# A change to a kernel

A Trainium2 kernel in raw Bass. Each change is traced through the code before it is run; then its result is given, and at the end why.

## The inputs

From the reference program:

~~~python
D_MODEL = 1024
BATCH = 1
SEQ = 512
DEPTH = 2
MLA_HEADS = 8
MLA_NOPE = 64
MLA_ROPE = 32
MLA_V = 64
Q_LORA = 384
KV_LORA = 256
MLA_WIDTH = MLA_HEADS * MLA_V
DIL_PAIRS = ((128, 1), (512, 4), (2048, 16))
DIL_GROUPS = 3
DIL_HEADS = 8
DIL_HD = 64
DIL_WIDTH = DIL_HEADS * DIL_HD
ROT_DIM = DIL_HD // 4
MIX_WIDTH = MLA_WIDTH + DIL_WIDTH
ROPE_THETA = 500000.0
Q_BLOCK = 128
EPS = 1e-6
IN_SPLITS = (Q_LORA, KV_LORA, MLA_ROPE, MLA_WIDTH, 3 * DIL_GROUPS * DIL_WIDTH, DIL_WIDTH)
IN_WIDTH = Q_LORA + KV_LORA + MLA_ROPE + MLA_WIDTH + 3 * DIL_GROUPS * DIL_WIDTH + DIL_WIDTH
GRID_W = 64
CTX_LEN = 256
N_Q_HEADS = 8
N_KV_HEADS = 2
HEAD_DIM = 64
Q_PER_KV = N_Q_HEADS // N_KV_HEADS
ATTN_WIDTH = N_Q_HEADS * HEAD_DIM
KV_WIDTH = N_KV_HEADS * HEAD_DIM
ROPE_THETA_2 = 10000.0
POOL_WINDOWS = (2, 4, 8, 16)
POOL_GROUP = 128
POOL_WIDTH = POOL_GROUP * len(POOL_WINDOWS)
SG_GROUPS = 4
SG_GROUP_WIDTH = 128
SG_CHUNK = 128
SG_WIDTH = SG_GROUPS * SG_GROUP_WIDTH
CONV_K = 3
def setup_inputs(seed=0):
    out = dict(first_inputs(seed))
    for name, value in second_inputs(seed + 1).items():
        if name != "x":
            out[name + "_2"] = value
    return out
def setup_inputs(seed=0):
    import zlib
    import numpy as np
    out = dict(_drawn_inputs(seed))
    spreads = {}
    factors = {'norm_g': 8.0,
     'q_norm_g': 8.0,
     'kv_norm_g': 8.0,
     'ctx_2': 5.451,
     'q_gain_2': 8.0,
     'k_gain_2': 8.0,
     'sg_gain_2': 4.651,
     'router_g_b_2': 20.897,
     'router_e_b_2': 22.484,
     'sg_b_2': 3.356}
    for name, (base, spread) in spreads.items():
        noise = np.random.default_rng([zlib.crc32(name.encode()), seed]).standard_normal(out[name].shape)
        drawn = base * np.exp(spread * noise) if base else spread * noise
        out[name] = __import__('jax').numpy.asarray(drawn.astype(out[name].dtype))
    for name, factor in factors.items():
        out[name] = (out[name] * factor).astype(out[name].dtype)
    return out
~~~

## The kernel

This version passes the check below. Parts that the changes do not touch are left out, as marked.

~~~python
import concourse.bass as bass
import numpy as np
from concourse import mybir
from contextlib import ExitStack
F32 = mybir.dt.float32
BF16 = mybir.dt.bfloat16
I32 = mybir.dt.int32
ALU = mybir.AluOpType
ACT = mybir.ActivationFunctionType
AX = mybir.AxisListType
ds = bass.ds
P = 128
S, D = 512, 1024
NT, KD = S // P, D // P
DEPTH = 2
EPS = 1e-6
Q_LORA, KV_LORA, ROPE_M = 384, 256, 32
# ... lines 18 to 29 left out
MODW = 6 * D
MCH = 256
# ... lines 32 to 42 left out
X_AT, XN_AT, W_AT, ARENA_AT = 0, 4096, 8192, 32768
POOL_WORDS = 46176
def first_block(nc, d, keep, stack, sems):
    ident, prmT, gB, mT, ones, eps = (keep[n] for n in ("ident", "prmT", "gB", "mT", "ones", "eps"))
    psA, psT, psSO = (keep[n] for n in ("psA", "psT", "psSO"))
    psS, psO = psSO[:, 0:3, :].rearrange("p a n -> p (a n)"), psSO[:, 3, :]
    def sb(name, shape, dt=F32):
        return stack.enter_context(nc.sbuf_tensor(name, shape, dt))
    def sem(name):
        return sems.enter_context(nc.semaphore(name))
    pool_mem = keep["pool_mem"]
# ... lines 54 to 69 left out
    mixT = by(at(ARENA_AT + 1120, 4096), KD)
# ... lines 71 to 181 left out
    QK_SLOT = (((1, 0, 1, 2), (2, 0, 2, 2), (1, 0, 1, 3)), ((2, 0, 2, 3), (1, 0, 1, 4), (2, 0, 2, 4)),
               ((1, 0, 1, 5), (1, 2048, 3, 1), (2, 0, 2, 5)), ((1, 0, 1, 6), (1, 2048, 3, 2), (2, 0, 2, 6)))
    engines = {}
# ... lines 185 to 189 left out
    if True:
        @on("sync")
        def _(sp):
            def load(slot, src, n):
                sp.dma_start(ring[slot][:, 0:n], src).then_inc(w_loaded[slot], 16)
            def gate_cols(src):
                sp.dma_start(ring[0][:, 3072:4096], src).then_inc(gw_loaded, 16)
            def queries_keys(L, hp, g):
                slot, at, loaded, _ = QK_SLOT[hp][g]
                sp.dma_start(ring[slot][:, at:at + 2048], d["w_qk"][L, hp, g]).then_inc(w_loaded[loaded], 16)
# ... lines 200 to 293 left out
            sp.dma_start(fg, d["final_g"].partition_broadcast(P)).then_inc(fg_loaded, 16)
# ... lines 295 to 303 left out
            for i, col in enumerate(GATE_COL):
                sp.dma_start(wm_flat[:, D * i:D * i + D], d["macc"][:, col:col + D]).then_inc(gates_loaded, 16)
# ... lines 306 to 311 left out
        def _(pool):
# ... lines 313 to 335 left out
            pairs = MODW // (2 * MCH)
# ... lines 337 to 344 left out
            pool.dma_start(ys, qtab[:].rearrange("p (o h) n -> p o (h n)", o=1).to_broadcast(list(ys.shape))).then_inc(ys_filled, 16)
            pool.wait_ge(ys_filled, 16)
        @on("tensor")
        def _(pe):
# ... lines 349 to 382 left out
            def project_qk(L, hp, g, c):
                slot, at, loaded, count = QK_SLOT[hp][g]
# ... lines 385 to 387 left out
            def project_v(L, hp, t):
                slot, count = (0, 2 + hp) if hp else (2, 1)
                pe.wait_ge(w_loaded[slot], 16 * (LOADS[slot] * L + count))
# ... lines 391 to 432 left out
            def dil_scores(L, hp, t):
# ... lines 434 to 442 left out
                score(1, 1024, 0, slice(0, S)).then_inc(s_ready, 1)
# ... lines 444 to 446 left out
            def dil_values(L, hp, t):
# ... lines 448 to 453 left out
                chunks = []
# ... lines 455 to 586 left out
        def _(act):
# ... lines 588 to 609 left out
            def latent_out(L, c, t):
                col, cols, normed = ((0, 384, Q_LORA), (384, 288, KV_LORA))[c]
# ... lines 612 to 615 left out
                nc.scalar.activation(cTP[:, t, col:col + cols], bank[:, 0:cols], ACT.Copy).then_inc(pa_copied[n % 2], 1)
# ... lines 617 to 709 left out
        def _(dve):
# ... lines 711 to 736 left out
            def hT_half(L, t):
# ... lines 738 to 740 left out
                nc.vector.tensor_tensor(hT[:, 4:KD, tile(t)], psT[:, 1, :].rearrange("p (k n) -> p k n", k=4),
                                        gain.to_broadcast([P, 4, P]), ALU.mult).then_inc(turned_copied[1], 1)
# ... lines 743 to 749 left out
            def rotated(hp, g, c):
# ... lines 751 to 754 left out
                nc.vector.tensor_tensor(out, out, swapped[:], ALU.add).then_inc(qk_roped, 1)
# ... lines 756 to 767 left out
            def gated_out(L, k, gate, n):
                dve.wait_ge(o_ready, 2 * (8 * L + k + 1))
                dve.wait_ge(*copied_of(PA * L + n))
                nc.vector.tensor_tensor(spread(mixT[:, k, :], L), by_tile(psO), by_tile(gate), ALU.mult).then_inc(o_copied, 1)
# ... lines 772 to 774 left out
            def fold_columns():
# ... lines 776 to 778 left out
                for c in range(4):
                    for b in range(4):
                        own, here = slice(32 * b, 32 * b + 32), slice(32 * c, 32 * c + 32)
# ... lines 782 to 807 left out
            for L in range(DEPTH):
# ... lines 809 to 862 left out
                for hp in range(4):
                    for t in range(NT):
                        m = 16 + 4 * hp + t
                        dve.wait_ge(s_ready, 2 * (STEPS * L + m) + 2)
                        for h in range(2):
# ... lines 868 to 871 left out
                            dve.sem_inc(negm_ready, 1)
                        if t == 0 and hp == 0:
                            gated_out(L, 3, gate_a[:, 1, :], PA_MLA[3] + 2)
                        elif t == 0:
                            dve.wait_ge(o_ready, 2 * (8 * L + 4 + hp))
                            nc.vector.tensor_copy(spread(mixT[:, 3 + hp, :], L), by_tile(psO)).then_inc(o_copied, 1)
# ... lines 878 to 903 left out
                def added(t, half):
# ... lines 905 to 907 left out
                    nc.vector.tensor_tensor(piece, piece, psA[:, half, :], ALU.add).then_inc(pa_copied[half], 1)
# ... lines 909 to 950 left out
EXPERTS, EG, D_EXP = 16, 4, 256
EXP_BUFS = 4
TOP = 2
CHUNKS = (TOP * S + EXPERTS * (P - 1)) // P
THR = CHUNKS + 1
def second_block(nc, d, keep, stack, sems):
    ident, prmT, gB, mT, ones, eps = (keep[n] for n in ("ident", "prmT", "gB", "mT", "ones", "eps"))
    psA, psT, psSO = (keep[n] for n in ("psA", "psT", "psSO"))
    psS, psO = psSO[:, 0:2, :], psSO[:, 2:4, :]
    def sb(name, shape, dt=F32):
        return stack.enter_context(nc.sbuf_tensor(name, shape, dt))
    def sem(name):
        return sems.enter_context(nc.semaphore(name))
    pool_mem = keep["pool_mem"]
# ... lines 965 to 969 left out
    mixT = flat_mix.rearrange("p (k n) -> p k n", k=KD)
    flat_aT = pool_mem[:, W_AT + 20480:W_AT + 24576]
    aT = flat_aT.rearrange("p (k n) -> p k n", k=KD)
    arena = pool_mem[:, ARENA_AT:ARENA_AT + 13408]
    def part(at, *shape):
        n = 1
        for s in shape:
            n *= s
        v = arena[:, at:at + n]
        if len(shape) == 2:
            return v.rearrange("p (a b) -> p a b", a=shape[0])
        if len(shape) == 3:
            return v.rearrange("p (a b c) -> p a b c", a=shape[0], b=shape[1])
        return v
# ... lines 984 to 1001 left out
    zc = part(10240, 4, S + 2)
    sgw, sggain = part(12296, 4, P), part(12808, 512)
    xg, xgT, ysb = part(0, 2, D), part(2048, 2, KD, P), part(4096, 2, D)
    ygat = part(0, TOP, NT, D)
    sg, hid, hidT = part(8192, 2, D_EXP), part(8704, 2, D_EXP), part(9216, 2, D_EXP)
    tab_at = 9728
    tri, low16, iota = part(tab_at, P), part(tab_at + P, EXPERTS, EXPERTS), part(tab_at + P + 256, P)
    thr, tokid = part(tab_at + 2 * P + 256, THR), part(tab_at + 2 * P + 256 + THR, TOP * NT)
    cno = part(tab_at + 2 * P + 264 + THR, THR)
# ... lines 1011 to 1017 stand in the diff
    selsum = part(tmp_at + 400 + 16 * THR, NT + 1, EXPERTS)
    nch, incl, excl = part(tmp_at + 272, EXPERTS), part(tmp_at + 288, EXPERTS), part(tmp_at + 304, EXPERTS)
    slot, ge_sum = part(tmp_at + 320, TOP * NT), part(tmp_at + 328, TOP * NT)
# ... lines 1021 to 1035 stand in the diff
    rtw = sb("rtw", [P, DEPTH, KD, EG + EXPERTS])
    rtb = sb("rtb", [P, DEPTH, EG + EXPERTS])
    poolw = sb("poolw", [P, 4, P])
# ... lines 1039 to 1047 left out
    gmax = sb("gmax", [P, NT])
# ... lines 1049 to 1051 left out
    ehot = sb("ehot", [P, 2, NT, EG])
    esel = sb("esel", [P, NT, EG])
# ... lines 1054 to 1057 left out
    idx = sb("idx", [P, CHUNKS + 3], I32)
# ... lines 1059 to 1061 left out
    waited = keep["waited"]
# ... lines 1063 to 1066 left out
    sgw_loaded = sem("sgw_loaded")
    counts_loaded = sem("counts_loaded")
    wo_loaded = [sem(f"wo_loaded{i}") for i in range(2)]
# ... lines 1070 to 1075 left out
    a_ready = sem("a_ready")
# ... lines 1077 to 1091 left out
    r_ready = sem("r_ready")
    r_exp = sem("r_exp")
    r_exps = sem("r_exps")
    mt_loaded = sem("mt_loaded")
    xs_stored = sem("xs_stored")
    sel_ready = sem("sel_ready")
    cnt_ready = sem("cnt_ready")
# ... lines 1099 to 1104 stand in the diff
            return [[sem(f"{name}{l}_{b}") for b in range(n)] for l in range(DEPTH)]
        return [sem(f"{name}{l}") for l in range(DEPTH)]
    exp_loaded = per_layer("exp_loaded", EXP_BUFS)
# ... lines 1108 to 1132 left out
    A_KV, A_CTX, A_POOL, A_PY, A_ODD, A_S = 4, 8, 10, 14, 18, 38
    def chunks(eng):
        return eng.value_load(plan[0:1, CHUNKS + 3:], min_val=EXPERTS, max_val=CHUNKS)
    def rows(ap):
        return ap.rearrange("a p k n -> p (a k) n")
    keep.update(w_q=w_q, w_kv=w_kv, w_p=w_p, cx=cx, mbrow=mbrow)
    engines = {}
# ... lines 1140 to 1156 left out
    def mean_square(act, i, src, junk, done):
        nc.scalar.activation(junk, src, ACT.Square, accum_out=ss2[:, i:i + 1])
        act.drain()
        nc.scalar.activation(rms2[:, i:i + 1], ss2[:, i:i + 1], ACT.Sqrt, scale=1.0 / D, bias=eps[:]).then_inc(done, 1)
# ... lines 1161 to 1188 left out
    keep.update(turn_tile=turn_rows_of, square_tile=square_tile, square_context=square_context, modulated_low=modulated_low,
                modulated_high=modulated_high, norm_residual=norm_residual)
    if True:
        @on("sync")
        def _(sp):
            sp.wait_ge(xf_ready, NT)
            sp.dma_start(rope2[:], d["rope_2"]).then_inc(tab_loaded, 16)
            for i, n in enumerate(("q_gain", "k_gain")):
                sp.dma_start(gains[:, i, :], d[n].partition_broadcast(P)).then_inc(tab_loaded, 16)
            for l in range(DEPTH):
                sp.dma_start(rtw[:, l], d["router_w"][l].rearrange("(k p) n -> p k n", p=P)).then_inc(tab_loaded, 16)
                sp.dma_start(rtb[:, l, :], d["router_b"][l].partition_broadcast(P)).then_inc(tab_loaded, 16)
            sp.dma_start(poolw[:], d["pool_w"].rearrange("g c d -> c g d")).then_inc(tab_loaded, 16)
# ... lines 1202 to 1225 stand in the diff
                    for b in range(EXP_BUFS):
                        c = EXP_BUFS * i + b
# ... lines 1228 to 1236 stand in the diff
            sp.wait_ge(moe_done, 1)
            sp.dma_start(wslot(4096 * ODD_SLOT[0]), w_i[:, :, 0:512]).then_inc(wodd_loaded[ODD_SLOT[0]], 16)
            for t in range(NT):
                sp.wait_ge(yg_loaded[t], 32)
            for c in range(1, 4):
                sp.dma_start(wslot(4096 * ODD_SLOT[c]), w_i[:, :, 512 * c:512 * c + 512]).then_inc(wodd_loaded[ODD_SLOT[c]], 16)
# ... lines 1243 to 1248 stand in the diff
                sp.wait_ge(h_ready, NT + t + 1)
                sp.dma_start(d["out"][t * P:(t + 1) * P, :], h[:, t, :]).then_inc(stored, 16)
            sp.wait_ge(stored, 16 * NT)
        @on("gpsimd")
        def _(pool):
# ... lines 1254 to 1257 left out
            for g, w in enumerate(POOL_W):
# ... lines 1259 to 1269 left out
                nc.gpsimd.tensor_tensor(pbuf[:, g, PAD:PAD + S], sums[:, b, 0:S], pbuf[:, g, PAD:PAD + S],
                                        ALU.subtract).then_inc(pooled, 1)
            def experts(l):
                def gather(c, b):
                    nc.gpsimd.tensor_copy(idx1[:, b:b + 1], idx[:, ds(c, 1)]).then_inc(idx_moved[l], 1)
                    pool.wait_ge(idx_moved[l], c - 1)
# ... lines 1276 to 1287 stand in the diff
                        with pool.If(c + 2 < n):
                            pool.wait_ge(xt_ready[l][1], c + 1)
                            pool.sem_inc(waited, 1)
                            gather(c + 2, b)
                pool.wait_ge(y_stored[l], 16 * n + 16)
                pool.sem_inc(waited, 1)
                for t in range(NT):
                    for i in range(TOP):
# ... lines 1296 to 1304 left out
        def _(pe):
            def turn(n, blocks):
                turn_blocks(pe, n, blocks)
            def fill(n, width, pairs):
                if n >= 2:
                    pe.wait_ge(a_copied, n - 1)
                for i, (lhs, rhs) in enumerate(pairs):
                    m = nc.tensor.matmul(psA[:, n % 2, 0:width], lhs, rhs, start=(i == 0), stop=(i == len(pairs) - 1))
# ... lines 1313 to 1324 stand in the diff
                for t in range(NT):
                    for half, (w, wait) in enumerate(halves):
                        n = 2 * t + half
                        if n >= 2:
                            pe.wait_ge(y2_added, 8 * l + n - 1)
                        for k in range(KD):
                            m = nc.tensor.matmul(psA[:, half, :], mixT[:, k, tile(t)], w[:, k, :],
                                                 start=(k == 0), stop=(k == KD - 1))
                        m.then_inc(y2_ready, 1)
                    if t >= 1:
# ... lines 1335 to 1342 stand in the diff
                pe.wait_ge(sel_ready, l + 1)
                flat_sum = selsum.rearrange("p t e -> p (t e)")
                every = (NT + 1) * EXPERTS
                for s in range(NT + 1):
                    at = s * EXPERTS
# ... lines 1348 to 1356 stand in the diff
                    pe.wait_ge(xg_loaded[l][b], 16 * use)
                    for half in range(2):
                        if not first:
# ... lines 1360 to 1371 left out
                def turn_hidden(c, b):
                    pe.wait_ge(hid_ready[l], c + 1)
                    for k in range(2):
                        m = nc.tensor.transpose(psS[:, b, tile(k)], hid[:, b, tile(k)], ident[:])
                    m.then_inc(ht_ready[l], 1)
                def down(c, b, w):
                    pe.wait_ge(ht_copied[l], c + 1)
                    for half in range(2):
                        pe.wait_ge(yc_copied[l], 2 * c + half + 1)
                        for k in range(2):
                            m = nc.tensor.matmul(psO[:, half, :], hidT[:, b, tile(k)],
# ... lines 1383 to 1390 stand in the diff
                with pe.Fori(0, (CHUNKS + 1) // EXP_BUFS) as i:
                    for w in range(EXP_BUFS):
                        c, b = EXP_BUFS * i + w, w % 2
# ... lines 1394 to 1406 left out
                pe.sem_inc(moe_done, 1)
# ... lines 1408 to 1446 left out
            pe.wait_ge(a_copied, A_PY)
# ... lines 1448 to 1490 left out
            pe.wait_ge(tab_loaded, 16 * 8)
            for g in range(4):
                pe.wait_ge(pooled, g + 1)
                fill(A_PY + g, S, [(poolw[:, g, :], pbuf[:, g, PAD:PAD + S])])
            pe.wait_ge(o2_copied, 4)
            pe.wait_ge(a_copied, A_ODD)
            out_product(0, ((wslot(12288), lambda: pe.wait_ge(wo_loaded[0], 16)),
                            (wslot(0), lambda: pe.wait_ge(wo_loaded[1], 16))))
            experts(0)
            def project_u(t):
                pe.wait_ge(t_copied, T_ODD + 2 * t + 2)
                fill(A_ODD + t, 512, [(aT[:, k, tile(t)], wslot(4096 * ODD_SLOT[0])[:, k, :]) for k in range(KD)])
            turn_tile(T_ODD, N_ODD, 0)
# ... lines 1504 to 1510 left out
            pe.wait_ge(sgw_loaded, 32)
# ... lines 1512 to 1514 left out
            for c, slot in enumerate(ODD_SLOT):
                if c == 0:
                    continue
                pe.wait_ge(wodd_loaded[slot], 32 if c == 4 else 16)
# ... lines 1519 to 1527 left out
            for t in range(NT):
# ... lines 1529 to 1532 left out
                m.then_inc(a_ready, 1)
# ... lines 1534 to 1539 left out
            out_product(1, ((wslot(0), lambda: pe.wait_ge(wodd_loaded[0], 32)),
                            (wslot(4096), lambda: pe.wait_ge(wodd_loaded[1], 32))))
            experts(1)
        @on("scalar")
        def _(act):
            def copy_out(n, out, src, func=ACT.Copy, **kw):
                act.wait_ge(a_ready, n + 1)
# ... lines 1547 to 1550 left out
            def experts(l, mul, shift):
# ... lines 1552 to 1572 left out
                act.sem_inc(y_stored[l], 16)
                act.wait_ge(plan_ready, l + 1)
# ... lines 1575 to 1591 left out
            for n in range(NT + CT):
                bank = psA[:, n % 2, :]
                act.wait_ge(a_ready, A_KV + n + 1)
# ... lines 1595 to 1598 left out
            act.sem_inc(n_rms, CT)
# ... lines 1600 to 1627 left out
            def values_out(j):
                act.wait_ge(o2_ready, NT * j + NT)
                nc.scalar.activation(mixT[:, j, :], psO[:, j % 2, :], ACT.Copy).then_inc(o2_copied, 1)
# ... lines 1631 to 1651 left out
            for t in range(NT):
                act.wait_ge(a_ready, A_ODD + 4 + t + 1)
# ... lines 1654 to 1665 left out
            for t in range(NT):
                act.wait_ge(a_ready, A_S + t + 1)
# ... lines 1668 to 1673 left out
        def _(dve):
            def modulated(first, out, width, mul, shift):
                for k in range(KD):
                    dve.wait_ge(t_ready, first + k + 1)
                    nc.vector.tensor_scalar(out[:, k, :], psT[:, (first + k) % 2, 0:width], amul[:, mul, k:k + 1],
                                            mT[:, shift + k:shift + k + 1], ALU.mult, ALU.add).then_inc(t_copied, 1)
# ... lines 1680 to 1682 left out
            def col(x, n=EG):
                return x.rearrange("p (t o) -> p t o", o=1).to_broadcast([P, NT, n])
            def add_output(l, mul, shift, lows):
                for t in range(NT):
                    for half in range(2):
# ... lines 1688 to 1692 left out
                        nc.vector.tensor_tensor(piece, piece, tmp, ALU.add).then_inc(y2_added, 1)
# ... lines 1694 to 1697 left out
            def first_hot(hot):
                nc.vector.tensor_tensor(prio_hot, hot, first4.rearrange("p (o n) -> p o n", o=1).to_broadcast([P, NT, EG]), ALU.mult)
                dve.drain()
                nc.vector.tensor_reduce(left[:], prio_hot, AX.X, ALU.max)
                dve.drain()
                nc.vector.tensor_tensor(hot, prio_hot, col(left[:]), ALU.is_equal)
# ... lines 1704 to 1709 stand in the diff
                dve.drain()
                nc.vector.tensor_reduce(gmax[:], lg[:, :, 0:EG], AX.X, ALU.max)
                dve.drain()
                nc.vector.tensor_tensor(ghot[:], lg[:, :, 0:EG], col(gmax[:]), ALU.is_equal)
                nc.vector.tensor_tensor(gexp[:], lg[:, :, 0:EG], col(gmax[:]), ALU.subtract).then_inc(r_exp, 1)
                dve.drain()
                first_hot(ghot[:])
                e4 = lg[:, :, EG:].rearrange("p t (g e) -> p t g e", g=EG)
                g4 = ghot[:, :, :].rearrange("p t (g o) -> p t g o", o=1).to_broadcast([P, NT, EG, EG])
                nc.vector.tensor_tensor(prod[:], e4, g4, ALU.mult)
# ... lines 1720 to 1746 stand in the diff
                    nc.vector.tensor_tensor(ehot[:, i], ehot[:, i], eexp[:], ALU.mult)
                dve.drain()
                nc.vector.tensor_reduce(wts[:], ehot[:], AX.X, ALU.add)
                dve.drain()
                nc.vector.tensor_tensor(left[:], wts[:, 0, :], wts[:, 1, :], ALU.add)
                dve.drain()
                nc.vector.tensor_tensor(gsum[:], gsum[:], left[:], ALU.mult)
                dve.drain()
                nc.vector.reciprocal(left[:], gsum[:])
                dve.drain()
# ... lines 1757 to 1762 stand in the diff
                out = big[:, 0:EXPERTS * (NT - 1)].rearrange("p (e j) -> p e j", e=EXPERTS)
                nc.vector.tensor_tensor(out, last.rearrange("p (e o) -> p e o", o=1).to_broadcast([P, EXPERTS, NT - 1]),
                                        thr[:, 1:NT].rearrange("p (o j) -> p o j", o=1).to_broadcast([P, EXPERTS, NT - 1]), ALU.is_gt)
                dve.drain()
                nc.vector.tensor_reduce(nch, out, AX.X, ALU.add)
                dve.drain()
                out = big[:, 0:EXPERTS * EXPERTS].rearrange("p (e j) -> p e j", e=EXPERTS)
                nc.vector.tensor_tensor(out, low16, nch.rearrange("p (o j) -> p o j", o=1).to_broadcast([P, EXPERTS, EXPERTS]), ALU.mult)
                dve.drain()
                nc.vector.tensor_reduce(incl, out, AX.X, ALU.add)
                dve.drain()
                out = big[:, 0:THR * EXPERTS].rearrange("p (c e) -> p c e", c=THR)
                nc.vector.tensor_tensor(out, cno.rearrange("p (c o) -> p c o", o=1).to_broadcast([P, THR, EXPERTS]),
                                        incl.rearrange("p (o e) -> p o e", o=1).to_broadcast([P, THR, EXPERTS]), ALU.is_ge)
                nc.vector.tensor_scalar(plan[:, CHUNKS + 3:], incl[:, EXPERTS - 1:EXPERTS], float(EXPERTS), None, ALU.add)
                nc.vector.tensor_tensor(excl, incl, nch, ALU.subtract)
                dve.drain()
                nc.vector.tensor_reduce(past[:, 0, :], out, AX.X, ALU.add)
# ... lines 1781 to 1786 stand in the diff
                dve.drain()
                nc.vector.scalar_tensor_tensor(at_slot, at_slot, float(P), cnt[:, 0:NT, :], ALU.mult, ALU.add)
                dve.drain()
                nc.vector.tensor_tensor(at_slot, at_slot, eno.rearrange("p (o e) -> p o e", o=1).to_broadcast([P, NT, EXPERTS]), ALU.add)
                dve.drain()
                out = big[:, 0:TOP * NT * EXPERTS]
                for i in range(TOP):
                    nc.vector.tensor_tensor(out[:, i * 64:(i + 1) * 64], sel[:, i, :], at_slot.rearrange("p t e -> p (t e)"), ALU.mult)
# ... lines 1795 to 1818 stand in the diff
                    dve.wait_ge(xt_ready[l][1], c + 1)
                    for k in range(4, KD):
                        m = nc.vector.tensor_scalar(xgT[:, b, k, :], psT[:, 1, (k - 4) * P:(k - 3) * P], amul[:, mul, k:k + 1],
                                                    mT[:, shift + k:shift + k + 1], ALU.mult, ALU.add)
# ... lines 1823 to 1826 left out
                def hidden_out(c, b):
                    dve.wait_ge(ht_ready[l], c + 1)
                    nc.vector.tensor_copy(hidT[:, b, :], psS[:, b, 0:D_EXP]).then_inc(ht_copied[l], 1)
# ... lines 1830 to 1835 left out
                dve.sem_inc(yc_copied[l], 2)
# ... lines 1837 to 1865 left out
            for t in range(NT):
                dve.wait_ge(sq_ready, t + 1)
                nc.vector.tensor_reduce(ssh[:, 10 * t:10 * t + 10], heads(sq[:, t % 2, :], 10), AX.X, ALU.add).then_inc(sq_used, 1)
            dve.wait_ge(sq_ready, 5)
            nc.vector.tensor_reduce(ssh[:, 40:44], heads(sq[:, 0, 0:CT * P], 4), AX.X, ALU.add).then_inc(sq_used, 1)
# ... lines 1871 to 1901 left out
            dve.sem_inc(qk_ready, 1)
# ... lines 1903 to 1908 left out
            def maximum(u):
# ... lines 1910 to 1916 left out
                dve.sem_inc(negm2_ready, 1)
# ... lines 1918 to 1955 left out
            dve.wait_ge(sgw_loaded, 32)
# ... lines 1957 to 1964 left out
            dve.wait_ge(a_copied, A_ODD + 20)
# ... lines 1966 to 1978 left out
            for g in range(4):
                nc.vector.tensor_tensor(mixT[:, 4 + g, :], hx[:, g, :], bg[:, g, :], ALU.mult).then_inc(yd_ready, 1)
# ... lines 1981 to 1990 left out
def layouts(inputs):
# ... lines 1992 to 1998 left out
    def tables(positions, dim, theta):
        c, s = rope(positions, dim, theta)
        both = np.stack([np.concatenate([c, c], -1), np.concatenate([-s, s], -1)])
# ... lines 2002 to 2012 left out
    out = {
# ... lines 2014 to 2019 left out
        "rope_2": axial, "pool_counts": (np.float32(1.0) / counts.astype(np.float32)),
        "final_g": f["final_g"],
        "mod_b_gates": f["mod_b_2"].reshape(2, 6, 1024)[:, [2, 5]].reshape(1, 4, 1024),
        "mod_w": f["mod_w_2"],
    }
    rows128, thr = np.arange(128), 24
    both = lambda a: np.broadcast_to(a, (128, a.shape[-1]))
    out["moe_tab"] = np.concatenate([
        rows128[:, None] < rows128[None, :],
# ... lines 2029 to 2035 stand in the diff
        out[n] = f[n + "_2"][0]
    paired = np.arange(512).reshape(2, 4, 64).transpose(1, 0, 2).reshape(-1)
    out["even_w_in"] = np.concatenate([out["even_w_in"][:, paired], out["even_w_in"][:, 512:]], 1)
    out["even_w_out"] = np.concatenate([out["even_w_out"][paired], out["even_w_out"][512:]], 0)
    for n in ("q_gain", "k_gain", "sg_gain"):
        out[n] = f[n + "_2"].reshape(-1)
    gate_up = np.concatenate([f["w_gate_2"], f["w_up_2"]], -1)
    out["w_gu"] = gate_up.reshape(2, 16, 8, 128, 512).transpose(0, 1, 3, 2, 4)
# ... lines 2044 to 2072 left out
def program(nc, d, out):
# ... lines 2074 to 2078 left out
    with ExitStack() as both:
        def sb(name, shape):
            return both.enter_context(nc.sbuf_tensor(name, shape, F32))
# ... lines 2082 to 2086 left out
            "pool_mem": sb("pool_mem", [P, POOL_WORDS]),
# ... lines 2088 to 2096 left out
        for name in ("waited", "xf_ready", "gates_loaded", "mb_loaded", "folded", "mod_ready", "gb_ready", "gb_copied", "cx_loaded",
                     "c_rms"):
            keep[name] = both.enter_context(nc.semaphore(name))
        keep["wi_loaded"] = [both.enter_context(nc.semaphore(f"wi_loaded{i}")) for i in range(3)]
# ... lines 2101 to 2137 left out
~~~

## The check

Each version is built for the chip and then run in the instruction-level simulator with its race detector on. The run must end, and the outputs must be finite and agree with the reference within bounds. A version can fail by a data race, a semaphore race, a deadlock, NaN or inf, wrong values, a read of memory that it has not written, or a refusal by the build. The simulator fills memory that was never written with NaN and refuses most reads of bytes that still belong to an earlier tile.

## Change 1, to the kernel above

~~~diff
--- before.py
+++ after.py
@@ -1011,7 +1011,9 @@
     at = tab_at + 2 * P + 264 + 2 * THR
     own, further, eno = part(at, THR), part(at + THR, EXPERTS), part(at + THR + EXPERTS, EXPERTS)
     first4 = part(at + THR + 2 * EXPERTS, EG)
-    TABW = 2 * P + 264 + 3 * THR + 2 * EXPERTS + EG
+    earlier = part(at + THR + 2 * EXPERTS + EG, EG, EG)
+    ranked = part(at + THR + 2 * EXPERTS + EG + EG * EG, TOP, EG)
+    TABW = 2 * P + 264 + 3 * THR + 2 * EXPERTS + EG + EG * EG + TOP * EG
     tmp_at = tab_at + TABW
     sel = part(tmp_at, TOP, NT * EXPERTS)
     cnt = part(tmp_at + 192, NT + 1, EXPERTS)
@@ -1021,15 +1023,20 @@
     at_slot = part(tmp_at + 336, NT, EXPERTS)
     prio_hot = part(tmp_at + 320, NT, EG)
     past, chunk_hot = part(tmp_at + 400, TOP * NT, THR), part(tmp_at + 400 + 8 * THR, TOP * NT, CHUNKS)
-    assert tmp_at + 400 + 16 * THR + (NT + 1) * EXPERTS <= 13408
+    tok_hot = part(tmp_at + 480 + 16 * THR, TOP * NT, EXPERTS)
+    at_rank = tmp_at + 608 + 16 * THR
+    ahead, beats, beaten = part(at_rank, NT, EG * EG), part(at_rank + 64, NT, EG), part(at_rank + 80, NT, EG)
+    first2, where = part(at_rank + 96, NT, EG), part(at_rank + 112, TOP * NT)
+    here = part(at_rank + 120, TOP * NT, EXPERTS)
+    assert at_rank + 248 <= 12296
     slot_hot = part(2048, TOP * NT, P)
-    big = part(0, 1024)
+    big = part(4096, 1024)
     w_q, w_kv, w_p = (wreg[:, a:a + KD * n].rearrange("p (k n) -> p k n", k=KD) for a, n in ((0, 512), (4096, 256), (8192, 512)))
     gate_sums = wreg[:, 12288:16384]
     def wslot(at, n=512, k=KD):
         return wreg[:, at:at + k * n].rearrange("p (k n) -> p k n", k=k)
-    gu_w = [wslot(0), wslot(6144), mixT[:, :, :], aT[:, :, :]]
-    down_w = [wslot(at, D, 2) for at in (4096, 10240, 12288, 14336)]
+    gu_w = [wslot(8192), wslot(0), mixT[:, :, :], aT[:, :, :]]
+    down_w = [wslot(at, D, 2) for at in (12288, 4096, 6144, 14336)]
     rope2 = sb("rope2", [P, 2, NT, HD])
     gains = sb("gains", [P, 2, HD])
     amul = keep["amul"]
@@ -1099,6 +1106,9 @@
     hot_ready = sem("hot_ready")
     idx_ready = sem("idx_ready")
     plan_ready = sem("plan_ready")
+    pos_ready = sem("pos_ready")
+    own_ready = sem("own_ready")
+    more_ready = sem("more_ready")
     moe_done = sem("moe_done")
     def per_layer(name, n=0):
         if n:
@@ -1202,24 +1212,30 @@
             w_o = d["even_w_out"].rearrange("(k p) n -> p k n", p=P)
             sp.wait_ge(t_ready, T_CTX)
             sp.dma_start(counts, d["pool_counts"].partition_broadcast(P)).then_inc(counts_loaded, 16)
+            sp.wait_ge(a_ready, A_PY)
+            sp.dma_start(wslot(0), w_o[:, :, 0:512]).then_inc(wo_loaded[0], 16)
             sp.wait_ge(gb_ready, 2 * NT)
-            sp.dma_start(wslot(12288), w_o[:, :, 0:512]).then_inc(wo_loaded[0], 16)
-            sp.wait_ge(a_ready, A_PY)
-            sp.dma_start(wslot(0), w_o[:, :, 512:1024]).then_inc(wo_loaded[1], 16)
+            sp.dma_start(wslot(4096), w_o[:, :, 512:1024]).then_inc(wo_loaded[1], 16)
             def load_expert(l, e, b, used=None):
                 if used is not None:
                     sp.wait_ge(yc_half[l][1], used)
                 sp.dma_start(gu_w[b], rows(d["w_gu"][l][e])).then_inc(exp_loaded[l][b], 16)
                 sp.dma_start(down_w[b], rows(d["w_dn"][l][e])).then_inc(exp_loaded[l][b], 16)
             def load_experts(l, norm):
-                sp.dma_start(part(tab_at, TABW), d["moe_tab"]).then_inc(mt_loaded, 16)
-                for b in range(3):
-                    load_expert(l, slice(b, b + 1), b)
-                for t in range(NT):
+                def store_rows(t):
                     sp.wait_ge(n_xn, norm + t + 1)
                     sp.dma_start(d["xs"][t * P:(t + 1) * P, :], xm[:, t, :]).then_inc(xs_stored, 16)
+                sp.dma_start(part(tab_at, TABW), d["moe_tab"]).then_inc(mt_loaded, 16)
+                for t in range(NT - 1):
+                    store_rows(t)
+                load_expert(l, slice(1, 2), 1)
+                store_rows(NT - 1)
+                load_expert(l, slice(2, 3), 2)
                 sp.wait_ge(r_ready, NT * (l + 1))
                 load_expert(l, slice(3, 4), 3)
+                if l == 0:
+                    sp.dma_start(sgw, d["sg_w"].rearrange("g p q -> p g q")).then_inc(sgw_loaded, 16)
+                    sp.dma_start(sggain, d["sg_gain"].partition_broadcast(P)).then_inc(sgw_loaded, 16)
                 sp.wait_ge(plan_ready, l + 1)
                 n = chunks(sp)
                 with sp.Fori(0, (CHUNKS - 1) // EXP_BUFS) as i:
@@ -1228,9 +1244,8 @@
                         with sp.If(c + EXP_BUFS < n):
                             e = sp.value_load(plan[0:1, ds(c + EXP_BUFS, 1)], min_val=0, max_val=EXPERTS - 1)
                             load_expert(l, ds(e, 1), b, c + 1)
+            load_expert(0, slice(0, 1), 0)
             sp.wait_ge(y2_ready, 8)
-            sp.dma_start(sgw, d["sg_w"].rearrange("g p q -> p g q")).then_inc(sgw_loaded, 16)
-            sp.dma_start(sggain, d["sg_gain"].partition_broadcast(P)).then_inc(sgw_loaded, 16)
             w_i = d["odd_w_in"].rearrange("(k p) n -> p k n", p=P)
             w_o = d["odd_w_out"].rearrange("(k p) n -> p k n", p=P)
             load_experts(0, N_MOE[0])
@@ -1243,6 +1258,8 @@
             for i, (slot, chunk) in enumerate(((3, w_i[:, :, 2048:2560]), (0, w_o[:, :, 0:512]), (1, w_o[:, :, 512:1024]))):
                 sp.wait_ge(a_ready, A_ODD + 4 * i + 4)
                 sp.dma_start(wslot(4096 * slot), chunk).then_inc(wodd_loaded[slot], 16)
+            sp.wait_ge(a_ready, A_ODD + 20)
+            load_expert(1, slice(0, 1), 0)
             sp.wait_ge(y2_ready, 16)
             load_experts(1, N_MOE[1])
             for t in range(NT):
@@ -1276,12 +1293,14 @@
                     pool.sem_inc(waited, 1)
                     pool.indirect_dma_start(xg[:, b, :], None, d["xs"], bass.IndirectOffsetOnAxis(idx1[:, b:b + 1], 0))\
                         .then_inc(xg_loaded[l][b], 16)
-                pool.wait_ge(plan_ready, l + 1)
                 pool.wait_ge(xs_stored, 16 * NT * (l + 1))
-                n = chunks(pool)
+                pool.wait_ge(own_ready, l + 1)
                 for b in range(2):
                     pool.indirect_dma_start(xg[:, b, :], None, d["xs"], bass.IndirectOffsetOnAxis(idx[:, b:b + 1], 0))\
                         .then_inc(xg_loaded[l][b], 16)
+                pool.wait_ge(plan_ready, l + 1)
+                n = chunks(pool)
+                pool.wait_ge(more_ready, l + 1)
                 with pool.Fori(0, (CHUNKS + 1) // 2) as i:
                     for b in range(2):
                         c = 2 * i + b
@@ -1313,12 +1332,13 @@
                 m.then_inc(a_ready, 1)
             def turn_tile(first, norm, t):
                 turn_rows_of(pe, first, norm, t)
-            def route(l, t):
+            def route(l, t, ks=range(KD)):
                 pe.wait_ge(t_copied, T_N2[l] + 2 * t + 2)
-                for k in range(KD):
+                for k in ks:
                     m = nc.tensor.matmul(psO[:, 0, t * 20:t * 20 + 20], aT[:, k, tile(t)], rtw[:, l, k, :],
                                          start=(k == 0), stop=(k == KD - 1))
-                m.then_inc(r_ready, 1)
+                if k == KD - 1:
+                    m.then_inc(r_ready, 1)
             def out_product(l, halves):
                 for w, wait in halves:
                     wait()
@@ -1335,8 +1355,9 @@
                         turn_tile(T_N2[l], N_MOE[l], t - 1)
                     if t >= 2:
                         route(l, t - 2)
+                route(l, 2, range(0, KD // 2))
                 turn_tile(T_N2[l], N_MOE[l], 3)
-                route(l, 2)
+                route(l, 2, range(KD // 2, KD))
                 route(l, 3)
             def experts(l):
                 pe.wait_ge(mt_loaded, 16 * (l + 1))
@@ -1348,9 +1369,17 @@
                     m = nc.tensor.matmul(psO[:, 1, at:every], ones[:] if s else tri, flat_sum[:, 0:every - at],
                                          start=(s == 0), stop=(s == NT))
                 m.then_inc(cnt_ready, 1)
+                for s in range(TOP * NT):
+                    if s % NT == 0:
+                        pe.wait_ge(pos_ready, TOP * l + s // NT + 1)
+                    m = nc.tensor.matmul(psS[:, 0, 0:EXPERTS], slot_hot[:, s, :], tok_hot[:, s, :],
+                                         start=(s == 0), stop=(s == TOP * NT - 1))
+                m.then_inc(idx_ready, 1)
+                pe.wait_ge(plan_ready, l + 1)
+                n = chunks(pe)
                 pe.wait_ge(hot_ready, l + 1)
                 for s in range(TOP * NT):
-                    m = nc.tensor.matmul(psS[:, 0, 0:CHUNKS], slot_hot[:, s, :], chunk_hot[:, s, :],
+                    m = nc.tensor.matmul(psS[:, 1, 0:CHUNKS - EXPERTS], slot_hot[:, s, :], chunk_hot[:, s, EXPERTS:],
                                          start=(s == 0), stop=(s == TOP * NT - 1))
                 m.then_inc(idx_ready, 1)
                 def turn_rows(c, b, use, first=False):
@@ -1383,8 +1412,6 @@
                                                  down_w[w][:, k, half * 512:half * 512 + 512],
                                                  start=(k == 0), stop=(k == 1))
                         m.then_inc(yc_half[l][half], 1)
-                pe.wait_ge(plan_ready, l + 1)
-                n = chunks(pe)
                 turn_rows(0, 0, 1, first=True)
                 turn_rows(1, 1, 1)
                 gate_up(0, 0, 0, 1)
@@ -1704,6 +1731,7 @@
                 dve.drain()
             def route(l):
                 dve.wait_ge(mt_loaded, 16 * l + 16)
+                nc.vector.memset(selsum[:, NT, :], 0.0)
                 dve.wait_ge(r_ready, NT * (l + 1))
                 nc.vector.tensor_tensor(lg[:], psO[:, 0, 0:80].rearrange("p (t n) -> p t n", t=NT),
                                         rtb[:, l, :].rearrange("p (o n) -> p o n", o=1).to_broadcast([P, NT, 20]), ALU.add)
@@ -1720,27 +1748,40 @@
                 dve.drain()
                 nc.vector.tensor_reduce(esel[:], prod[:, :, :, :].rearrange("p t g e -> p t e g"), AX.X, ALU.add)
                 dve.drain()
+                pairs = ahead.rearrange("p t (a b) -> p t a b", a=EG)
+                nc.vector.tensor_tensor(pairs, esel[:].rearrange("p t (o b) -> p t o b", o=1).to_broadcast([P, NT, EG, EG]),
+                                        esel[:].rearrange("p t (a o) -> p t a o", o=1).to_broadcast([P, NT, EG, EG]), ALU.is_ge)
                 nc.vector.tensor_reduce(gmax[:], esel[:], AX.X, ALU.max)
                 dve.drain()
-                nc.vector.tensor_tensor(ehot[:, 0], esel[:], col(gmax[:]), ALU.is_equal)
+                nc.vector.tensor_tensor(ahead, ahead, earlier.rearrange("p (o a) b -> p o (a b)", o=1).to_broadcast([P, NT, EG * EG]), ALU.mult)
                 nc.vector.tensor_tensor(eexp[:], esel[:], col(gmax[:]), ALU.subtract).then_inc(r_exp, 1)
                 dve.drain()
-                first_hot(ehot[:, 0])
-                nc.vector.scalar_tensor_tensor(esel[:], ehot[:, 0], -3e38, esel[:], ALU.mult, ALU.add)
-                dve.drain()
-                nc.vector.tensor_reduce(gmax[:], esel[:], AX.X, ALU.max)
-                dve.drain()
-                nc.vector.tensor_tensor(ehot[:, 1], esel[:], col(gmax[:]), ALU.is_equal)
-                dve.drain()
-                first_hot(ehot[:, 1])
+                nc.vector.tensor_reduce(beaten, pairs, AX.X, ALU.add)
+                nc.vector.tensor_reduce(beats, ahead.rearrange("p t (a b) -> p t b a", a=EG), AX.X, ALU.add)
+                dve.drain()
+                nc.vector.tensor_tensor(beats, beaten, beats, ALU.subtract)
+                dve.drain()
+                def at_rank(i):
+                    return ranked[:, i, :].rearrange("p (o e) -> p o e", o=1).to_broadcast([P, NT, EG])
+                nc.vector.tensor_tensor(first2, at_rank(1), beats, ALU.is_ge)
+                for i in range(TOP):
+                    nc.vector.tensor_tensor(ehot[:, i], at_rank(i), beats, ALU.is_equal)
+                dve.drain()
+                flat_sum = selsum[:, 0:NT].rearrange("p t e -> p (t e)")
+                nc.vector.tensor_tensor(flat_sum.rearrange("p (t g e) -> p t g e", t=NT, g=EG),
+                                        first2.rearrange("p t (o e) -> p t o e", o=1).to_broadcast([P, NT, EG, EG]),
+                                        g4, ALU.mult).then_inc(sel_ready, 1)
                 for i in range(TOP):
                     nc.vector.tensor_tensor(sel[:, i, :].rearrange("p (t g e) -> p t g e", t=NT, g=EG),
                                             ehot[:, i].rearrange("p t (o e) -> p t o e", o=1).to_broadcast([P, NT, EG, EG]),
                                             g4, ALU.mult)
                 dve.drain()
-                flat_sum = selsum[:, 0:NT].rearrange("p t e -> p (t e)")
-                nc.vector.memset(selsum[:, NT, :], 0.0)
-                nc.vector.tensor_tensor(flat_sum, sel[:, 0, :], sel[:, 1, :], ALU.add).then_inc(sel_ready, 1)
+                def each(x, n):
+                    return x.rearrange("p (s o) -> p s o", o=1).to_broadcast([P, x.shape[-1], n])
+                def along(x, m, n):
+                    return x.rearrange("p (o n) -> p o n", o=1).to_broadcast([P, m, n])
+                by_slot = sel.rearrange("p i (t e) -> p (i t) e", e=EXPERTS)
+                nc.vector.tensor_tensor(tok_hot, by_slot, each(tokid, EXPERTS), ALU.mult)
                 dve.wait_ge(r_exps, 2 * l + 2)
                 nc.vector.tensor_reduce(gsum[:], gexp[:], AX.X, ALU.add)
                 for i in range(TOP):
@@ -1757,6 +1798,16 @@
                 nc.vector.tensor_tensor(wts[:], wts[:], left[:].rearrange("p (o t) -> p o t", o=1).to_broadcast([P, TOP, NT]),
                                         ALU.mult)
                 dve.wait_ge(cnt_ready, l + 1)
+                for i in range(TOP):
+                    nc.vector.tensor_tensor(here[:, NT * i:NT * i + NT, :].rearrange("p t e -> p (t e)"), sel[:, i, :],
+                                            psO[:, 1, 0:NT * EXPERTS], ALU.mult)
+                dve.drain()
+                nc.vector.tensor_reduce(where, here, AX.X, ALU.add)
+                dve.drain()
+                for i in range(TOP):
+                    own_slots = slice(NT * i, NT * i + NT)
+                    nc.vector.tensor_tensor(slot_hot[:, own_slots, :], along(iota, NT, P), each(where[:, own_slots], P),
+                                            ALU.is_equal).then_inc(pos_ready, 1)
                 nc.vector.tensor_copy(cnt.rearrange("p t e -> p (t e)"), psO[:, 1, 0:(NT + 1) * EXPERTS])
                 dve.drain()
                 last = cnt[:, NT, :]
@@ -1781,6 +1832,12 @@
                 nc.vector.tensor_tensor(excl, excl, further, ALU.add)
                 dve.drain()
                 nc.vector.tensor_tensor(plan[:, 0:THR], past[:, 0, :], own, ALU.add)
+                dve.drain()
+                dve.sem_inc(plan_ready, 1)
+                dve.wait_ge(idx_ready, 2 * l + 1)
+                nc.vector.tensor_copy(idx[:, 0:EXPERTS], psS[:, 0, 0:EXPERTS])
+                dve.drain()
+                dve.sem_inc(own_ready, 1)
                 nc.vector.scalar_tensor_tensor(at_slot, cnt[:, 0:NT, :], float(P),
                                                excl.rearrange("p (o e) -> p o e", o=1).to_broadcast([P, NT, EXPERTS]),
                                                ALU.is_ge, ALU.mult)
@@ -1795,24 +1852,21 @@
                 dve.drain()
                 nc.vector.tensor_reduce(slot, out.rearrange("p (s e) -> p s e", e=EXPERTS), AX.X, ALU.add)
                 dve.drain()
-                def each(x, n):
-                    return x.rearrange("p (s o) -> p s o", o=1).to_broadcast([P, TOP * NT, n])
-                def along(x, n):
-                    return x.rearrange("p (o n) -> p o n", o=1).to_broadcast([P, TOP * NT, n])
-                nc.vector.tensor_tensor(past, each(slot, THR), along(thr, THR), ALU.is_ge)
+                nc.vector.tensor_tensor(past, each(slot, THR), along(thr, TOP * NT, THR), ALU.is_ge)
                 nc.vector.tensor_copy(slots[:], slot)
                 dve.drain()
                 nc.vector.tensor_reduce(ge_sum, past, AX.X, ALU.add)
-                nc.vector.tensor_tensor(chunk_hot, past[:, :, 0:CHUNKS], past[:, :, 1:], ALU.subtract)
-                dve.drain()
-                nc.vector.tensor_tensor(chunk_hot, chunk_hot, each(tokid, CHUNKS), ALU.mult)
+                over = slice(EXPERTS, CHUNKS)
+                nc.vector.tensor_tensor(chunk_hot[:, :, over], past[:, :, over], past[:, :, EXPERTS + 1:THR], ALU.subtract)
+                dve.drain()
+                nc.vector.tensor_tensor(chunk_hot[:, :, over], chunk_hot[:, :, over], each(tokid, CHUNKS - EXPERTS), ALU.mult)
                 nc.vector.scalar_tensor_tensor(slot, ge_sum, -float(P), slot, ALU.mult, ALU.add)
                 dve.drain()
-                nc.vector.tensor_tensor(slot_hot, along(iota, P), each(slot, P), ALU.is_equal).then_inc(hot_ready, 1)
-                dve.wait_ge(idx_ready, l + 1)
-                nc.vector.tensor_copy(idx[:, 0:CHUNKS], psS[:, 0, 0:CHUNKS])
-                dve.drain()
-                dve.sem_inc(plan_ready, 1)
+                nc.vector.tensor_tensor(slot_hot, along(iota, TOP * NT, P), each(slot, P), ALU.is_equal).then_inc(hot_ready, 1)
+                dve.wait_ge(idx_ready, 2 * l + 2)
+                nc.vector.tensor_copy(idx[:, EXPERTS:CHUNKS], psS[:, 1, 0:CHUNKS - EXPERTS])
+                dve.drain()
+                dve.sem_inc(more_ready, 1)
             def experts(l, mul, shift):
                 route(l)
                 def rows_out(c, b):
@@ -2029,7 +2083,8 @@
         both(np.tri(16).reshape(1, 256)), both(rows128[None] - 128), both(128 * np.arange(thr)[None]),
         np.tile(rows128[:, None] + 128 * np.arange(4)[None], (1, 2)), both(np.arange(thr)[None] - 16),
         both(np.where(np.arange(thr) < 16, np.arange(thr), 0)[None]), both(15 - np.arange(16)[None]),
-        both(128 * np.arange(16)[None]), both(np.arange(4, 0, -1)[None])], -1).astype(np.float32)
+        both(128 * np.arange(16)[None]), both(np.arange(4, 0, -1)[None]), both(np.tri(4, 4, -1).reshape(1, 16)),
+        both((np.arange(2)[:, None] - 3 + np.arange(4)[None]).reshape(1, 8))], -1).astype(np.float32)
     out["router_w"] = np.concatenate([f["router_g_w_2"], f["router_e_w_2"]], -1)
     out["router_b"] = np.concatenate([f["router_g_b_2"], f["router_e_b_2"]], -1)
     for n in ("ctx", "even_w_in", "even_w_out", "odd_w_in", "odd_w_out", "pool_w", "sg_w"):
~~~

### Trace

1. Hunks in order.
 - 1011: tables `earlier` and `ranked` join the table block, and `tmp_at` moves. New arena parts are `tok_hot`, `ahead`, `beats`, `beaten`, `first2`, `where`, `here`. `big` moves from 0 to 4096. `gu_w[0]` becomes `wslot(8192)` and `gu_w[1]` becomes `wslot(0)`; `down_w` sits at 12288, 4096, 6144, 14336.
 - 1099: semaphores `pos_ready`, `own_ready`, `more_ready`.
 - 1202: on sync, the two `w_o` halves go to `wslot(0)` and `wslot(4096)`; row stores interleave with expert loads; the `sgw` load moves.
 - 1228 and 1243: expert 0 is prefetched for layers 0 and 1.
 - 1276: gpsimd gathers after `own_ready`, then waits `plan_ready` and `more_ready`.
 - 1313, 1335: `route(l, 2)` is split by k.
 - 1348, 1383: two index products, in `psS` banks 0 and 1; `chunks(pe)` moves earlier.
 - 1704 to 1795: vector routing is rewritten, with first-chunk indices taken from `where`.
 - 2029: two tables are appended to `moe_tab`.

2. Arena sums. `CHUNKS = 3056 // 128 = 23`, `THR = 24`, and `TABW = 256+264+72+32+4+16+8 = 652`, so `tmp_at = 10380`. `at = 10296`; `first4` is 10352..10356, `earlier` 10356..10372, `ranked` 10372..10380. From `tmp_at`: `past` 400..592, `chunk_hot` 592..776, `selsum` 784..864, `tok_hot` 864..992, `ahead` 992..1056, `beats` to 1072, `beaten` to 1088, `first2` to 1104, `where` to 1112, `here` to 1240. The end is 11620, below 12296, so the assertion holds and `sgw` at 12296 is clear of them.

3. Are the new ranks right? `pairs[a,b]` is `esel[b] >= esel[a]`. It is a view of `ahead`, which is masked with `np.tri(4, 4, -1)` (b < a) before both reductions, a drain standing between. So `beaten[x]` = L, the earlier experts at least as large, and `beats[x]` = (3 - x) - G, where G counts later ones strictly larger. The difference is L + G - 3 + x, that is rank - 3 + x. `ranked[i,x] = i - 3 + x`, so equality picks rank i and `is_ge` with i = 1 picks ranks 0 and 1. Ties go to the earlier expert. This closes.

4. The even output product. Sync now runs `sp.dma_start(wslot(0), w_o[:, :, 0:512]).then_inc(wo_loaded[0], 16)` and `sp.dma_start(wslot(4096), w_o[:, :, 512:1024]).then_inc(wo_loaded[1], 16)`. Which bytes does the tensor engine read? Its call is in no hunk: `out_product(0, ((wslot(12288), lambda: pe.wait_ge(wo_loaded[0], 16)), (wslot(0), lambda: pe.wait_ge(wo_loaded[1], 16))))`. Half 0 therefore reads words 12288..16384 of `wreg`, and half 1 reads 0..4096. After the change, 0..4096 holds columns 0:512 of `w_o`, the wrong half for half 1, and 4096..8192 is not read by this product at all. Words 12288..16384 hold `gate_sums`, or whatever overwrites them.

5. What overwrites them? Right after the second `w_o` load, sync issues `load_expert(0, slice(0, 1), 0)`. `used` is None, so no wait on `yc_half` applies. It writes `gu_w[0]` = 8192..12288 and `down_w[0]` = `wslot(12288, D, 2)` = 12288..14336. The next wait on sync, `sp.wait_ge(y2_ready, 8)`, comes after these loads.

6. Is the `down_w[0]` write ordered with the read of `wslot(12288)`? The last sync waits before it are `a_ready` at `A_PY` and `gb_ready` at 8. Neither is the completion of `out_product(0)`, whose increments are on `y2_ready`. On the other side, the tensor engine waits for `t >= 0` on `o2_copied`, `a_copied`, `wo_loaded[0]` and `wo_loaded[1]`, then reads. Each `wo_loaded` semaphore reaches 16 when its own load lands. The later loads count on `exp_loaded[0][0]`, and `out_product` has no wait on that. The Trainium skill's DMA page says two DMAs through one engine are not ordered and the completion semaphore is the ordering an author has, so queue position gives nothing here. For t = 0, half 0, the matmuls for k = 0..3 read `w[:, k, :]` at 12288 + 512k, which is 12288..14336, exactly the range being written. t = 1, 2 and 3 read it again. Nothing orders the write and the reads: a data race, independent of timing.

7. The order test in reverse: could the load be forced to finish before the product, through the second `w_o` load? No, because the expert load is issued after it and has its own semaphore. Could the product be forced to finish first? No, because sync waits for `y2_ready` only afterwards. The suspicion stands.

8. First-chunk indices. `where` is the sum of `sel` times `psO[:, 1, ...]`, the exclusive count, starting at 0. It is compared with `iota`, whose table entry is `both(rows128[None] - 128)`, values -128..-1. The old path subtracted `128 * ge_sum`, with `thr[0] = 0` making `ge_sum` the chunk plus one, so its slots fell in -128..-1. `where` gets no such shift. Equality never holds, `slot_hot` is all zero for the first product, and `idx[:, 0:EXPERTS]` becomes 0. Every first chunk would gather token 0. This is a second, later fault, giving wrong values.

9. Index buffers and banks. The first product writes `psS` bank 0; the vector copy waits `idx_ready` 2l+1, and only afterwards is `slot_hot` (2048..3072) rewritten, so that reuse is ordered. The second product waits `hot_ready` and uses bank 1; its copy waits 2l+2. `pos_ready` counts 2l+1 then 2l+2, matching s = 0 and s = 4. Each vector multiply takes one PSUM input, `psO`, which is legal. `over` is 16:23 against `past` 17:24, seven columns each, matching the product width.

10. Early gathers. `xg` is 0..2048, while `big` now covers 4096..5120, so the vector work after `own_ready` does not touch the gathers' destination. The tensor and gpsimd count loads wait `plan_ready`, incremented after a drain that follows the `plan` writes. Gpsimd also waits `more_ready` before the loop that may gather chunk 16 and above. The split `route(l, 2)` keeps k = 0..3 with start and k = 4..7 with stop, and increments `r_ready` once. The intervening turn uses `psT`, by its consumers `modulated_low` and `modulated_high`; the lines of the turn are left out.

11. Layer 1: `out_product(1)` reads `wslot(0)` and `wslot(4096)`, while the prefetch writes 8192..14336. Those ranges are disjoint, and the prefetch waits `a_ready` at `A_ODD + 20`.

12. Ranking. The unordered write of `down_w[0]` over the `wslot(12288)` operand is met first, in the even output product, on every schedule. The product would also use wrong weights, and step 8 gives zero indices later; both show only in values. With the race detector on, the forecast is a data race.

Verdict before the run: it fails with a data race (chance of passing: 2 in 100).

### Result

The version failed with a data race.

~~~text
RaceCondition: Single-core race (core 0)
READ(pool_mem) without proper synchronization with prior op WRITE(pool_mem) that updates exp_loaded0_0 to 32, but this READ only waited on exp_loaded0_0 >= 0. The prior op is SDMA packets on HWDGE queue of SP (qSPDynamicHW) engines 0,1,2,3,4,5,6,7,8,9,10,11,12,13,14,15 (#119 on engine 0).
Prior Instruction I-240 :  SP DMACopy out=[dt.float32@pool_mem_set+20480:[[46176, 128], [1, 2048]]] in=[dt.float32@in_w_dn_set:[[2048, 128], [1, 2048]]] queue=qSPDynamicHW mode=Copy oob_is_err=True cce_op=AluOpType.bypass single_packet=False ant_dge_precooked=True  update:S[exp_loaded0_0]+=16
Current Instruction I-5584 :  PE Matmult wait:S[wo_loaded1]>=16 out=[dt.float32@psA_set:[[1024, 128], [1, 512]]] in=[dt.float32@pool_mem_set+20480:[[46176, 128], [1, 512]], dt.float32@pool_mem_set+24576:[[46176, 128], [1, 128]]] start_tensor_calc=True stop_tensor_calc=False tile_size=(128, 128) tile_position=(0, 0) 
~~~

## Trying a fix

Steps 4 to 6 found this: I-5584 waits `wo_loaded1` and reads word 20480, which is `W_AT` 8192 plus 12288, where I-240 writes `down_w[0]` under `exp_loaded0_0`. The repair supplies the product with the slots the loads fill. Step 8's missing shift of `where` is mended too.

~~~diff
--- before.py
+++ after.py
@@ -1522,6 +1522,6 @@
             pe.wait_ge(o2_copied, 4)
             pe.wait_ge(a_copied, A_ODD)
-            out_product(0, ((wslot(12288), lambda: pe.wait_ge(wo_loaded[0], 16)),
-                            (wslot(0), lambda: pe.wait_ge(wo_loaded[1], 16))))
+            out_product(0, ((wslot(0), lambda: pe.wait_ge(wo_loaded[0], 16)),
+                            (wslot(4096), lambda: pe.wait_ge(wo_loaded[1], 16))))
             experts(0)
             def project_u(t):
@@ -1805,4 +1805,6 @@
                 nc.vector.tensor_reduce(where, here, AX.X, ALU.add)
                 dve.drain()
+                nc.vector.tensor_scalar(where, where, -float(P), None, ALU.add)
+                dve.drain()
                 for i in range(TOP):
                     own_slots = slice(NT * i, NT * i + NT)
~~~

The product then reads words 0..8192, each half behind its own load, and expert 0 writes only 8192..14336. Experts 1 and 2 overwrite 0..8192 only after `y2_ready` reaches 8. Positions 0..127 become -128..-1 and match `iota`; larger ones still match nothing. No semaphore count changes. The risk left is an earlier tenant of words 6144..8192 or of the arena in the lines left out, which the first race may have hidden. Chance of passing: 80 in 100.

The patched version passed the check.

The pass confirms that the race at the output product is gone and that the values are within bounds. The patched version was not run on a chip. The first hunk cures the fault and gives up nothing. The second was never tested alone, so no run shows by itself what step 8 predicts. Waiting for `y2_ready` before the prefetch would end the race too, but would give up the early load and leave the wrong `w_o` columns. The forecast's remark on earlier tenants of words 6144..8192 rests on left-out lines.

## Why change 1 failed

Before the change, sync waited for `y2_ready` 8 before any expert load, so the product had finished reading when the first expert arrived. The prefetch gave up that wait, and disjoint slots have to stand in for it. The rule is that a load over bytes that another engine reads has to be issued after a wait for those reads, or the reads have to come after a wait for the load's completion. By the Trainium skill's DMA page, a place in the queue behind another DMA does not replace such a wait. A chip would be harmed: even with lucky timing, half 0 multiplies bytes that are not `w_o`, and half 1 uses columns 0:512 instead of 512:1024 (not run).

The second fault's rule is that both sides of an `ALU.is_equal` have to share one origin.

The trace in hindsight. The forecast was right. Steps 4 to 6 decided it, from the stale call to the unordered `down_w[0]` write. A slip: step 6 says the tensor engine waits "for `t >= 0` on `o2_copied`"; the line is `pe.wait_ge(o2_copied, 4)`. The sums of step 2, the rank algebra of step 3 and the slot ranges of step 11 hold.

Step 8's second fault is real by the code: `iota` holds -128..-1 while `where` starts at 0. The patched version does not have it, since it subtracts 128 from `where` before the comparison; the wrong values themselves were not run. The result settles the race of step 6. Step 10 leaned on left-out turn lines, without effect on the finding.

To carry over. When a change relocates staged weights and prefetches other data into the vacated slots, list every consumer of the old slots, including calls outside the diff, and check that each reads the new address and is either ordered against the prefetch, by a wait on one side or the other, or reads a range disjoint from it. When a comparison drops an intermediate offset, check the printed range of the constant table it compares with.
